# A change to a kernel

A Trainium2 kernel in raw Bass. Each change is traced through the code before it is run; then its result is given, and at the end why.

## The inputs

From the reference program:

~~~python
D_MODEL = 1024
BATCH = 1
SEQ = 512
DEPTH = 2
GRID_W = 64
CTX_LEN = 256
N_MIXERS = 2
RET_HEADS = 4
RET_QK_DIM = D_MODEL // RET_HEADS
RET_V_DIM = 2 * D_MODEL // RET_HEADS
RET_CHUNK = 128
ROPE_BASE = 10000.0
NA_HEADS = 16
NA_HEAD_DIM = D_MODEL // NA_HEADS
NA_MAX_KH = 8
NA_KW = 16
FFN_DIM = 2816
CONV_W = 3
NORM_EPS = 1e-6
kernel_name = "hybrid_retention_natten_convffn_dit"
_drawn_inputs = setup_inputs
def setup_inputs(seed: int = 0) -> dict:
    key = jax.random.key(seed)
    ks = jax.random.split(key, 24)
    f32 = jnp.float32
    n_ret = (DEPTH + 1) // 2
    n_na = DEPTH // 2
    kh = min(NA_MAX_KH, SEQ // GRID_W)
    nrm = lambda k, shape, fan_in: jax.random.normal(k, shape, f32) * fan_in ** -0.5
    hk = RET_HEADS * RET_QK_DIM
    hv = RET_HEADS * RET_V_DIM
    dlog0 = jnp.asarray(np.log(-np.log(1.0 - 2.0 ** (-5.0 - np.arange(RET_HEADS)))).astype(np.float32))
    return {
        "x": jax.random.normal(ks[0], (BATCH, SEQ, D_MODEL), f32),
        "c": jax.random.normal(ks[1], (BATCH, D_MODEL), f32),
        "ctx": jax.random.normal(ks[2], (BATCH, CTX_LEN, D_MODEL), f32),
        "c_ctx": jax.random.normal(ks[3], (D_MODEL,), f32),
        "ada_w": nrm(ks[4], (DEPTH, D_MODEL, 6 * D_MODEL), D_MODEL),
        "ada_b": 0.02 * jax.random.normal(ks[5], (DEPTH, 6 * D_MODEL), f32),
        "norm1_w": 1.0 + 0.02 * jax.random.normal(ks[6], (DEPTH, D_MODEL), f32),
        "norm2_w": 1.0 + 0.02 * jax.random.normal(ks[7], (DEPTH, D_MODEL), f32),
        "ret_w_in": nrm(ks[8], (n_ret, D_MODEL, 2 * hk + 2 * hv), D_MODEL),
        "ret_decay_fwd": dlog0[None] + 0.01 * jax.random.normal(ks[9], (n_ret, RET_HEADS), f32),
        "ret_decay_bwd": dlog0[None] + 0.01 * jax.random.normal(ks[10], (n_ret, RET_HEADS), f32),
        "ret_w_out": nrm(ks[11], (n_ret, hv, D_MODEL), hv),
        "na_w_qkv": nrm(ks[12], (n_na, D_MODEL, 3 * D_MODEL), D_MODEL),
        "na_rpb": 0.02 * jax.random.normal(ks[13], (n_na, NA_HEADS, 2 * kh - 1, 2 * NA_KW - 1), f32),
        "na_w_out": nrm(ks[14], (n_na, D_MODEL, D_MODEL), D_MODEL),
        "ffn_w_up": nrm(ks[15], (DEPTH, D_MODEL, 2 * FFN_DIM), D_MODEL),
        "ffn_conv_w": nrm(ks[16], (DEPTH, CONV_W, 2 * FFN_DIM), CONV_W),
        "ffn_conv_b": 0.02 * jax.random.normal(ks[17], (DEPTH, 2 * FFN_DIM), f32),
        "ffn_w_down": nrm(ks[18], (DEPTH, FFN_DIM, D_MODEL), FFN_DIM),
        "final_norm_w": 1.0 + 0.02 * jax.random.normal(ks[19], (D_MODEL,), f32),
    }
def setup_inputs(seed=0):
    import zlib
    import numpy as np
    out = dict(_drawn_inputs(seed))
    spreads = {}
    factors = {'norm1_w': 2.852,
     'norm2_w': 3.109,
     'na_rpb': 49.229,
     'ffn_conv_b': 3.662,
     'final_norm_w': 7.915}
    for name, (base, spread) in spreads.items():
        noise = np.random.default_rng([zlib.crc32(name.encode()), seed]).standard_normal(out[name].shape)
        drawn = base * np.exp(spread * noise) if base else spread * noise
        out[name] = __import__('jax').numpy.asarray(drawn.astype(out[name].dtype))
    for name, factor in factors.items():
        out[name] = (out[name] * factor).astype(out[name].dtype)
    return out
~~~

## The kernel

This version passes the check below. Parts that the changes do not touch are left out, as marked.

~~~python
from contextlib import ExitStack, contextmanager
import numpy as np
import concourse.bass as bass
from concourse import mybir
F32 = mybir.dt.float32
F32R = mybir.dt.float32r
ALU = mybir.AluOpType
ACT = mybir.ActivationFunctionType
P = 128
D = 1024
KC = D // P
LAT, CTX = 512, 256
TOK = LAT + CTX
ROWS, COLS = LAT // 64, 64
EPS = 1e-6
RH, RQK, RV = 4, 256, 512
VC = RV // P
TT = TOK // P
NH, ND, NKW = 16, 64, 16
NP = NH // 2
QB = 4
F = 2816
FC = F // P
GROUPS = (8, 8, 6)
UP_ADA, FIRST_ADA, DOWN_ADA = (1, 1, 1), (3, 3, 2), (2, 2, 2)
# ... lines 26 to 32 stand in the diff
OUT_ORDER = [(m, n) for m in range(4) for n in range(NP - 1)] + [(m, NP - 1) for m in range(4)]
OUT_ORDER += [(m, n) for m in range(4, KC) for n in range(NP)]
SMALL = (("cond", 16), ("norm_w", 40), ("ada_b", 96), ("dlog", 8), ("cos_r", 8), ("sin_r", 8),
         ("cos_c", 64), ("sin_c", 64), ("conv", 2 * FC * 8), ("ident", P))
NSMALL = sum(n for _, n in SMALL)
# ... lines 38 to 42 left out
    def up(self, k=1):
        self.n += k
        return self.now()
# ... lines 46 to 58 left out
class AccLine:
# ... lines 60 to 66 left out
        before = self.taken[i].now()
# ... lines 68 to 70 left out
        got = self.next(counted)
        self.turn = turn
        return got
    def steps_at(self, tiles0, tiles1):
        return [(self.full, tiles0 + tiles1), (self.taken[0], tiles0), (self.taken[1], tiles1)]
# ... lines 76 to 82 stand in the diff
            return ctx.enter_context(nc.semaphore(name))
        def sb(name, shape, dt=F32, stack=ctx):
            return stack.enter_context(nc.sbuf_tensor(name, shape, dt))
        with ExitStack() as part:
            x = sb("x", [P, KC, TOK], stack=part)
        pt_hi = sb("pt_hi", [P, TT, QB * P], F32R)
        pt_lo = sb("pt_lo", [P, TT, QB * P], F32R)
        h_hi = sb("h_hi", [P, KC, TOK], F32R)
        h_lo = sb("h_lo", [P, KC, TOK], F32R)
        raw = [sb(f"raw{i}", [P, D]) for i in range(2)]
        w_hi = [sb(f"w_hi{i}", [P, D], F32R) for i in range(2)]
        w_lo = [sb(f"w_lo{i}", [P, D], F32R) for i in range(2)]
        small = sb("small", [P, NSMALL])
        mod = sb("mod", [P, 2, 48, 2])
        norm_a = sb("norm_a", [P, KC, 2])
        silu_c = sb("silu_c", [P, KC, 2])
        nothing = sb("nothing", [P, 1])
        ones = sb("ones", [P, P])
        ss = sb("ss", [P, TOK])
        S = [sb(f"scratch{i}", [P, 1024 if i == 3 else 896]) for i in range(4)]
        mod_new = sb("mod_new", [P, 8, 2])
        lift = sb("lift", [P, KC])
        rms = sb("rms", [P, 8])
        at, cols = 0, {}
        for name, n in SMALL:
            cols[name] = small[:, at:at + n]
            at += n
        cond = cols["cond"].rearrange("p (k c) -> p k c", c=2)
        norm_w = cols["norm_w"].rearrange("p (n k) -> p n k", k=KC)
        ada_b = cols["ada_b"].rearrange("p (l j) -> p l j", l=2)
        conv = cols["conv"].rearrange("p (l f c) -> p l f c", l=2, c=8)
        ident = cols["ident"]
        with ExitStack() as stage:
            ada_raw = sb("ada_raw", [P, D], stack=stage)
# ... lines 117 to 122 stand in the diff
                vg_hi = sb("vg_hi", [P, VC * TOK], F32R, part)
                vg_lo = sb("vg_lo", [P, VC * TOK], F32R, part)
                vo = sb("vo", [P, VC, TOK], stack=part)
                p_hi = [sb(f"p_hi{i}", [P, LAT], F32R, part) for i in range(2)]
                p_lo = [sb(f"p_lo{i}", [P, LAT], F32R, part) for i in range(2)]
                dist = sb("dist", [P, 896], stack=part)
                near = sb("near", [P, 896], stack=part)
                far = sb("far", [P, 640], stack=part)
                logs = sb("logs", [P, RH, 8], stack=part)
                head_logs = sb("head_logs", [P, 8], stack=part)
            with ExitStack() as part:
                act_hi = sb("act_hi", [P, 8, TOK], F32R, part)
                act_lo = sb("act_lo", [P, 8, TOK], F32R, part)
# ... lines 136 to 141 left out
        with ExitStack() as stage:
# ... lines 143 to 147 left out
            nv_hi = sb("nv_hi", [P, TT, 2, P], F32R, stage)
            nv_lo = sb("nv_lo", [P, TT, 2, P], F32R, stage)
            prob = [sb(f"prob{a}", [P, TILES[a][1] * P + CTX], stack=stage) for a in range(QB)]
            bias = [sb(f"bias{i}", [P, 3, LAT], stack=stage) for i in range(2)]
            no_hi = sb("no_hi", [P, NP, LAT], F32R, stage)
            no_lo = sb("no_lo", [P, NP, LAT], F32R, stage)
            top = sb("top", [P, 2, 8], stack=stage)
        spare1, spare3 = [z[:, :] for z in spare1], [z[:, :] for z in spare3]
        spare2 = [z[:, 4:6, :].rearrange("p a t -> p (a t)") for z in (no_hi, no_lo)]
        acc = [ctx.enter_context(nc.psum_tensor(f"acc{i}", [P, 2 * LAT], F32)) for i in range(2)]
# ... lines 158 to 164 stand in the diff
        x_loaded = [sem(f"x_loaded{i}") for i in range(4)]
# ... lines 166 to 173 stand in the diff
        vec_step = sem("vec_step")
        sq_done, sq_added = sem("sq_done"), sem("sq_added")
        x_half, sq_half, spread_half = sem("x_half"), sem("sq_half"), sem("spread_half")
        sums_done, root_done, roots_ready, spread_done = sem("sums_done"), sem("root_done"), sem("roots_ready"), sem("spread_done")
        norm_t, h_hi_done, h_lo_done = sem("norm_t"), sem("h_hi_done"), sem("h_lo_done")
        dist_ready, decay_exp = sem("dist_ready"), sem("decay_exp")
        v_used, v_full, v_hi_done, v_lo_done = sem("v_used"), sem("v_full"), sem("v_hi_done"), sem("v_lo_done")
        rope_done, qk_hi_done, qk_lo_done = sem("rope_done"), sem("qk_hi_done"), sem("qk_lo_done")
        p_hi_done, p_lo_done, pv_done, o_taken = sem("p_hi_done"), sem("p_lo_done"), sem("pv_done"), sem("o_taken")
        gate_mul, gate_hi, gate_lo = sem("gate_mul"), sem("gate_hi"), sem("gate_lo")
        conv_done, silu_done, act_mul = sem("conv_done"), sem("silu_done"), sem("act_mul")
        act_hi_done, act_lo_done = sem("act_hi_done"), sem("act_lo_done")
        rel_in, bias_done, parked = sem("rel_in"), sem("bias_done"), sem("parked")
        x_back = [sem("x_back0"), sem("x_back1")]
        n_hi_done = sem("n_hi_done")
        s_full, s_taken, max_done, exp_done = sem("s_full"), sem("s_taken"), sem("max_done"), sem("exp_done")
        prob_done, pt_hi_done = sem("prob_done"), sem("pt_hi_done")
        npv_done, no_taken = sem("npv_done"), sem("no_taken")
        q_full, q_taken, out_used = sem("q_full"), sem("q_taken"), sem("out_used")
        x_ready, x_out = sem("x_ready"), sem("x_out")
# ... lines 194 to 197 left out
        def value_groups(first):
            a0 = [(4 + j, acc[0][:, j * LAT:(j + 1) * LAT]) for j in range(2)]
            if not first:
                return a0, [], [(t, o_ps[:, t, :]) for t in range(4)]
            return a0, [(j, acc[1][:, j * LAT:(j + 1) * LAT]) for j in range(2)], [(t, o_ps[:, t, :]) for t in (2, 3)]
        def score_place(i, c0, n):
            at = (i % 2) * LAT + c0
            return acc[1][:, at:at + n]
        block = ctx.enter_context(nc.Block())
        @block.sync
        def _(sp):
# ... lines 209 to 216 stand in the diff
                if k in (0, 2):
                    sp.dma_start(raw[k // 2][:, :], weights[k // 2, :, :]).then_inc(raw_in[k // 2], 16)
            with sp.Fori(1, CHUNKS // 2) as i:
                for slot in range(2):
                    sp.wait_ge(lo_split, i * 2 + (slot - 1))
                    sp.dma_start(raw[slot][:, :], weights[bass.ds(i * 2 + slot, 1), :, :].rearrange("a p n -> p (a n)"))\
                      .then_inc(raw_in[slot], 16)
            for k in range(KC):
                sp.wait_ge(x_ready, k + 1)
                sp.dma_start(out[:, k, :], x[:, k, 0:LAT]).then_inc(x_out, 16)
            sp.wait_ge(x_out, 16 * KC)
        @block.gpsimd
        def _(pool):
# ... lines 230 to 236 stand in the diff
                pool.dma_start(ada_raw[:, :], ada[bass.ds(i, 1), :, :].rearrange("a p n -> p (a n)")).then_inc(ada_in, 16)
            pool.wait_ge(norm_t, 2 * KC + 1)
            pool.dma_start(masks[:, :, :], masks_in).then_inc(masks_loaded, 16)
            zeros = [nv_hi[:, :, :, :].bitcast(F32), nv_lo[:, :, :, :].bitcast(F32)] + [prob[a][:, :] for a in range(QB)]
            zeros += [bias[i][:, :, :] for i in range(2)]
            for z in zeros:
                nc.gpsimd.memset(z, 0.0).then_inc(set_up, 1)
            pool.wait_ge(norm_t, 3 * KC)
            pool.dma_start(park, x[:, :, 0:LAT]).then_inc(parked, 16)
            rels, biases, taken = Tally(), Tally(), Tally()
            def load_rel(c, hh):
                pool.dma_start(rel[hh][:, :], bias_in[bass.ds(c * 2 + hh, 1), :, :].rearrange("a p n -> p (a n)"))\
# ... lines 249 to 271 left out
            pool.dma_start(x[:, 0:4, 0:LAT], park[:, 0:4, :]).then_inc(x_back[0], 16)
            pool.dma_start(x[:, 4:KC, 0:LAT], park[:, 4:KC, :]).then_inc(x_back[1], 16)
        @block.tensor
        def _(pe):
            A = AccLine()
            chunk, diags, halves = Tally(), Tally(), Tally()
            squares_added, h_split, p_split, gates_split, act_split = (Tally() for _ in range(5))
# ... lines 279 to 298 left out
            def product(tile, w, blocks, hi, lo, parts, ready=None):
                last = len(blocks) - 1
                for n, b in enumerate(blocks):
                    if ready is not None:
                        ready(n)
                    for m, (wt, mv) in enumerate(((w[0], hi), (w[0], lo), (w[1], hi))):
                        for c0, cn, _ in parts:
                            mm = nc.tensor.matmul(tile[:, c0:c0 + cn], wt[:, b * P:(b + 1) * P], mv[:, n, c0:c0 + cn],
                                                  start=(n == 0 and m == 0), stop=(n == last and m == 2))
                mm.then_inc(acc_full, 1)
            def project(hi, lo, parts, ready=None):
                w = next_chunk()
# ... lines 311 to 339 stand in the diff
                mm.then_inc(shift_made, 1)
            def token_sums(n, width):
                pe.wait_ge(sq_added, squares_added.up(n))
                for t in range(width // P):
                    mm = nc.tensor.matmul(sums[:, 2 * t:2 * t + 2], ss[:, t * P:(t + 1) * P], ones[:, 0:2], start=True, stop=True)
                mm.then_inc(sums_done, 1)
            def spread_roots(parts, twice=False):
                pe.wait_ge(roots_ready, diags.up())
                for t in range((parts[-1][0] + parts[-1][1]) // P):
                    mm = nc.tensor.matmul(spread[:, t * P:(t + 1) * P], rms[:, t:t + 1].to_broadcast([P, P]), ident,
                                          start=True, stop=True)
                    if twice and t == LAT // P - 1:
                        mm.then_inc(spread_half, 1)
                mm.then_inc(spread_done, 1)
            def idle(n, what=None, place=None):
                what = ident if what is None else what
                for _ in range(n):
                    nc.tensor.matmul(o_ps[:, 2, 0:P] if place is None else place, what, what, start=True, stop=True)
# ... lines 358 to 361 left out
            def final_sums(width, ends=False):
# ... lines 363 to 365 left out
                pe.wait_ge(sq_added, squares_added.up(KC) - 1)
                for t in range(width // P):
                    mm = nc.tensor.matmul(sums[:, 2 * t:2 * t + 2], ss[:, t * P:(t + 1) * P], ones[:, 0:2],
                                          start=(t == 0), stop=False)
                mm.then_inc(sq_added, 1)
                keep_busy(4)
                pe.wait_ge(sq_half, halves.up())
                for t in range(width // P):
                    if t == half // P:
                        pe.wait_ge(sq_done, squares_added.now())
                    mm = nc.tensor.matmul(sums[:, 2 * t:2 * t + 2], S[1][:, t * P:(t + 1) * P], ones[:, 0:2],
                                          start=False, stop=(t == width // P - 1))
                mm.then_inc(sums_done, 1)
            def project_two(parts, ready, spare, tiles=None):
# ... lines 380 to 383 left out
                for n in range(KC):
                    ready(n)
                    for tile, w in jobs:
                        for m, (wt, mv) in enumerate(((w[0], h_hi), (w[0], h_lo), (w[1], h_hi))):
                            for c0, cn, _ in parts:
                                mm = nc.tensor.matmul(tile[:, c0:c0 + cn], wt[:, n * P:(n + 1) * P], mv[:, n, c0:c0 + cn],
                                                      start=(n == 0 and m == 0), stop=(n == KC - 1 and m == 2))
                        if n == KC - 1:
                            mm.then_inc(acc_full, 1)
            def h_ready(first):
                return lambda n: pe.wait_ge(h_lo_done, first + n + 1)
# ... lines 395 to 404 left out
            def token_values(first, ready):
                groups = value_groups(first)
                open_at(0)
                if first:
                    open_at(1)
                for s in range(4):
                    wh, wl = next_chunk()
                    for d in range(2):
                        k, last = 2 * s + d, s == 3 and d == 1
                        if ready is not None:
                            ready(k)
                        for group, full in zip(groups, (acc_full, acc_full, v_full)):
                            for t, tile in group:
                                for m, (hs, ws) in enumerate(((h_hi, wh), (h_lo, wh), (h_hi, wl))):
                                    mm = nc.tensor.matmul(tile, hs[:, k, t * P:(t + 1) * P], ws[:, d * RV:(d + 1) * RV],
# ... lines 420 to 432 stand in the diff
                    pe.wait_ge(acc_taken[1], before)
                    pe.wait_ge(qk_lo_done, qk_split.up(4))
                elif i > 1:
                    pe.wait_ge(acc_taken[1], before - 1)
                for k0, q0, qn, c0, _, _, _ in BLOCKS[i]:
                    tile = score_place(i, c0, qn)
                    for d in range(2):
                        for m, (kt, q_left) in enumerate(((qk_hi, qk_hi), (qk_hi, qk_lo), (qk_lo, qk_hi))):
                            mm = nc.tensor.matmul(tile, kt[:, d, k0:k0 + P], q_left[:, 2 + d, q0:q0 + qn],
                                                  start=(d == 0 and m == 0), stop=(d == 1 and m == 2))
                mm.then_inc(acc_full, 1)
            def values(i):
                context = i == 6
                pe.wait_ge(p_lo_done, p_split.up())
                for vc in range(VC):
                    tile = acc[0][:, vc * CTX:(vc + 1) * CTX] if context else o_ps[:, vc, :]
                    for n, (_, _, qn, p0, _, _, t) in enumerate(BLOCKS[i]):
                        c0 = t * RV + vc * P
                        for m, (vt, pt) in enumerate(((vg_hi, p_hi), (vg_hi, p_lo), (vg_lo, p_hi))):
                            mm = nc.tensor.matmul(tile, vt[:, c0:c0 + P], pt[i % 2][:, p0:p0 + qn],
                                                  start=((context or i == 0) and n == 0 and m == 0),
                                                  stop=(i >= 5 and n == len(BLOCKS[i]) - 1 and m == 2))
                mm.then_inc(acc_full if context else pv_done, 1)
# ... lines 456 to 458 left out
            def head_attention(first):
# ... lines 460 to 465 left out
                pe.wait_ge(v_lo_done, v_split.up(2 if first else 4))
# ... lines 467 to 478 left out
            def out_projection(final=False):
# ... lines 480 to 483 left out
                if final:
                    w = next_chunk()
                    tiles = []
                    for n0, n1 in ((0, VC - 1), (VC - 1, VC)):
                        pe.wait_ge(gate_lo, gates_split.up(n1 - n0))
                        for m in range(2):
                            if n0 == 0:
                                tiles.append(open_acc())
                            for n in range(n0, n1):
                                for p, (wt, mv) in enumerate(((w[0], hi), (w[0], lo), (w[1], hi))):
                                    for c0, cn, _ in PARTS:
                                        mm = nc.tensor.matmul(tiles[m][:, c0:c0 + cn], wt[:, (m * VC + n) * P:(m * VC + n + 1) * P],
# ... lines 496 to 703 left out
        def _(act):
# ... lines 705 to 707 left out
            squares_added, normed, dists, ropes, p_split, value_steps, o_left = (Tally() for _ in range(7))
            gated_chunks, gates_split, convs, products, decays = Tally(), Tally(), Tally(), Tally(), Tally()
            v_chunks, v_ends, x_halves = Tally(), Tally(), Tally()
            def split(spare=None):
                r = raw_slot[0]
                raw_slot[0] = 1 - r
                if spare is None:
                    i = slot[0]
                    slot[0] = 1 - i
                act.wait_ge(raw_in[r], raws[r].up(16))
                nc.scalar.activation(w_hi[i][:, :] if spare is None else spare[0], raw[r][:, :], ACT.Copy).then_inc(hi_split, 1)
# ... lines 719 to 726 left out
            def squares(src, n, width, loaded=None):
                for k in range(n):
                    if loaded is not None and k % 2 == 0:
                        act.wait_ge(loaded[k // 2], 16)
                    if k >= 2:
                        act.wait_ge(sq_added, squares_added.now() + k - 1)
                    nc.scalar.activation(S[k % 2][:, 0:width], src[:, k, 0:width], ACT.Square).then_inc(sq_done, 1)
                squares_added.up(n)
            def load_root():
                nc.scalar.activation(nothing[:, :], ones[:, 0:1], ACT.Sqrt)
            def root(n, width, loaded=False):
                if not loaded:
                    load_root()
                act.wait_ge(sums_done, roots.up())
                t = width // P
                nc.scalar.activation(rms[:, 0:t], sums[:, 0:2 * t].rearrange("p (t c) -> p t c", c=2)[:, :, 0],
                                     ACT.Sqrt, bias=EPS, scale=1.0 / n).then_inc(root_done, 1)
# ... lines 744 to 746 left out
            def final_square(i, after, m0, j, width, place=None):
                act.wait_ge(acc_taken[i], after)
                act.wait_ge(sq_added, squares_added.up() - 2)
                xm = x[:, bass.ds(m0 + j, 1), 0:width].rearrange("p a t -> p (a t)")
                nc.scalar.activation(S[j % 2 if place is None else place][:, 0:width], xm, ACT.Square)\
                  .then_inc(sq_done, 1)
            def last_square(i, after, width):
                half = LAT if width == TOK else LAT // 2
                act.wait_ge(sq_added, squares_added.up() - 2)
                act.wait_ge(x_half, x_halves.up())
                nc.scalar.activation(S[1][:, 0:half], x[:, KC - 1, 0:half], ACT.Square).then_inc(sq_half, 1)
# ... lines 758 to 770 stand in the diff
                        ins = nc.scalar.activation(S[k % 2][:, c0:c0 + cn], S[2 + k % 2][:, c0:c0 + cn], ACT.Identity,
                                                   scale=norm_a[:, k, c:c + 1], bias=mod[:, 0, k, c:c + 1])
# ... lines 773 to 778 stand in the diff
                        value_split()
            def norm(layer, shift, parts):
                width = TOK if len(parts) > 1 else LAT
                root(D, width, True)
                for k in range(KC):
                    act.wait_ge(norm_t, normed.up())
                    for c0, cn, c in parts:
                        ins = nc.scalar.activation(h_hi[:, k, c0:c0 + cn], S[2 + k % 2][:, c0:c0 + cn], ACT.Identity,
                                                   bias=mod[:, layer, shift + k, c:c + 1])
                    ins.then_inc(h_hi_done, 1)
            def key_hi(j):
                i, tile = wait_full()
                nc.scalar.activation(qk_hi[:, j, LAT:TOK], tile[:, LAT:TOK], ACT.Copy).then_inc(qk_hi_done, 1)
                split()
                act.wait_ge(rope_done, ropes.up())
                nc.scalar.activation(qk_hi[:, j, 0:LAT], S[2][:, 0:LAT], ACT.Copy).then_inc(qk_hi_done, 1)
# ... lines 795 to 801 left out
            def take_values(first):
                for group, n in zip(value_groups(first), (0, 1, None)):
# ... lines 804 to 807 left out
                    for t, tile in group:
                        nc.scalar.activation(vg_hi[:, t * RV:(t + 1) * RV], tile, ACT.Copy).then_inc(v_hi_done, 1)
# ... lines 810 to 825 left out
            def decay_tables():
                act.wait_ge(dist_ready, dists.up())
                nc.scalar.activation(near[:, :], S[0][:, :], ACT.Exp, scale=head_logs[:, 0:1]).then_inc(decay_exp, 1)
                nc.scalar.activation(S[1][:, :], S[1][:, :], ACT.Exp, scale=head_logs[:, 1:2]).then_inc(decay_exp, 1)
# ... lines 830 to 835 left out
            def gate(g, i, tile):
                nc.scalar.activation(S[2 + g % 2][:, 0:TOK], tile[:, 0:TOK], ACT.Silu).then_inc(acc_taken[i], 1)
# ... lines 838 to 878 left out
            def ffn(layer, parts, ends):
                width = parts[-1][0] + parts[-1][1]
                def inner(f, splits, spare=None):
                    nc.scalar.activation(nothing[:, :], silu_c[:, 0, 0:1], ACT.Silu)
                    for j in range(2):
# ... lines 884 to 888 left out
                        for c0, cn, c in parts:
                            ins = nc.scalar.activation(u[j][:, c0 + c + 1:c0 + c + 1 + cn], tile[:, c0:c0 + cn], ACT.Copy)
                        ins.then_inc(acc_taken[i], 1)
# ... lines 892 to 895 left out
                    nc.scalar.activation(S[2][:, 0:w], S[0][:, 0:w], ACT.Silu).then_inc(silu_done, 1)
# ... lines 897 to 900 left out
                    nc.scalar.activation(act_hi[:, bass.ds(f, 1), 0:width].rearrange("p a t -> p (a t)"),
                                         S[3][:, 0:width], ACT.Copy).then_inc(act_hi_done, 1)
                for n, size in enumerate(GROUPS):
# ... lines 904 to 923 left out
                    if last:
                        for m in range(2):
# ... lines 926 to 930 left out
                            if m:
                                last_square(t, after, width)
                            else:
                                final_square(t, after, 6, m, width)
                            if not ends and m == 0:
# ... lines 936 to 944 stand in the diff
            head_front(True)
            head_attention(True)
            steps = [(raws[0], 128), (raws[1], 128), (squares_added, VC), (dists, 1), (decays, 4), (ropes, 4), (p_split, 7)]
            steps += [(value_steps, 6), (o_left, 1), (gated_chunks, 4), (gates_split, 4), (v_chunks, 3), (v_ends, 1)]
            with turns(act, RH - 1, A.steps_at(*HEAD_A) + [(roots, 1)] + steps):
# ... lines 950 to 970 left out
            def exps(i):
# ... lines 972 to 976 left out
                nc.scalar.activation(prob[a][:, c0:c0 + wn], S[i % 2][:, 0:wn], ACT.Exp, bias=top[:, i % 2, 1:2],
                                     accum_out=top[:, i % 2, 2:3])
                nc.scalar.activation(prob[a][:, c1:c1 + CTX], S[i % 2][:, wn:wn + CTX], ACT.Exp, bias=top[:, i % 2, 1:2],
                                     accum_out=top[:, i % 2, 3:4]).then_inc(exp_done, 1)
# ... lines 981 to 991 left out
            def take_values():
                _, tile = wait_at(1)
                nc.scalar.activation(S[2][:, 0:TOK], tile[:, 0:TOK], ACT.Copy).then_inc(acc_taken[1], 1)
                split()
            def take_keys(i, hh, full, splits=1):
                if hh == 0:
                    act.wait_ge(acc_full, full)
                for half in range(2):
                    nc.scalar.activation(nk_hi[half * ND:(half + 1) * ND, hh, :], acc[i][hh * ND:(hh + 1) * ND, 0:TOK],
                                         ACT.Copy).then_inc(n_hi_done, 1)
# ... lines 1002 to 1076 left out
        def _(dve):
            A = AccLine()
            hi_splits, slot, raw_slot = Tally(), [0], [0]
            h_split, ada_loads, own_steps, squares_made, h_hi_made, ada_made = (Tally() for _ in range(6))
# ... lines 1081 to 1083 left out
            def step(ins):
                ins.then_inc(vec_step, 1)
                dve.wait_ge(vec_step, own_steps.up())
            def split(spare=None):
                r = raw_slot[0]
                raw_slot[0] = 1 - r
                if spare is None:
                    i = slot[0]
                    slot[0] = 1 - i
                hi, lo = (w_hi[i][:, :], w_lo[i][:, :]) if spare is None else spare
                dve.wait_ge(hi_split, hi_splits.up())
                nc.vector.tensor_tensor(lo, raw[r][:, :], hi.bitcast(F32), ALU.subtract).then_inc(lo_split, 1)
# ... lines 1096 to 1102 left out
            def add_squares(n, width):
                for k in range(n):
                    dve.wait_ge(sq_done, squares_made.up())
                    if k == 0:
                        ins = nc.vector.tensor_copy(ss[:, 0:width], S[0][:, 0:width])
                    else:
                        dve.wait_ge(sq_added, squares_made.now() - 1)
                        ins = nc.vector.tensor_tensor(ss[:, 0:width], ss[:, 0:width], S[k % 2][:, 0:width], ALU.add)
                    ins.then_inc(sq_added, 1)
            def add_square(j, width):
                dve.wait_ge(sq_done, squares_made.up())
                dve.wait_ge(sq_added, squares_made.now() - 1)
                nc.vector.tensor_tensor(ss[:, 0:width], ss[:, 0:width], S[j][:, 0:width], ALU.add).then_inc(sq_added, 1)
            def one_over(width):
                t = width // P
                dve.wait_ge(root_done, roots.up())
                nc.vector.reciprocal(rms[:, 0:t], rms[:, 0:t]).then_inc(roots_ready, 1)
            def rooted():
# ... lines 1121 to 1169 stand in the diff
                split()
                normed.up(KC)
                h_split.up(KC)
            def start_logs():
                dve.wait_ge(set_up, 2)
                dve.wait_ge(logs_done, 1)
                step(nc.vector.tensor_scalar(logs[:, :, 0:2], logs[:, :, 0:2], -1.0, None, ALU.mult))
                nc.vector.tensor_scalar(logs[:, :, 2:3], logs[:, :, 0:1], 512.0, None, ALU.mult)
                nc.vector.tensor_scalar(logs[:, :, 3:4], logs[:, :, 1:2], -1.0, None, ALU.mult)
                nc.vector.tensor_scalar(logs[:, :, 4:5], logs[:, :, 1:2], 256.0, None, ALU.mult)
                step(nc.vector.memset(logs[:, :, 5:8], 0.0))
            def ada_step(j, waste, conds=2):
                dve.wait_ge(ada_in, ada_loads.up(16))
# ... lines 1183 to 1185 left out
                nc.vector.tensor_tensor_reduce(ada_raw[:, :], ada_raw[:, :], silu_rows[:, 0, :], 1.0, 0.0, ALU.mult, ALU.add,
                                               mod_new[:, j, 0:1]).then_inc(ada_used, 1)
                ada_made.up()
            def take_ada(layer, j, n, conds=2):
                dve.wait_ge(ada_used, ada_made.now())
# ... lines 1191 to 1193 left out
            def norm(layer, which, shift, parts, by_column):
# ... lines 1195 to 1205 left out
                def scaled(k):
                    for c0, cn, c in parts:
# ... lines 1208 to 1213 left out
                        ins = nc.vector.scalar_tensor_tensor(o, a, norm_a[:, k, c:c + 1], b, ALU.mult, ALU.mult)
                    ins.then_inc(norm_t, 1)
                scaled(0)
                scaled(1)
                for k in range(KC):
                    dve.wait_ge(norm_t, normed.up())
                    dve.wait_ge(h_hi_done, h_hi_made.up())
                    for c0, cn, c in parts:
                        ins = nc.vector.scalar_tensor_tensor(h_lo[:, k, c0:c0 + cn], S[2 + k % 2][:, c0:c0 + cn],
                                                             mod[:, layer, shift + k, c:c + 1],
                                                             h_hi[:, k, c0:c0 + cn].bitcast(F32), ALU.add, ALU.subtract)
                    ins.then_inc(h_lo_done, 1)
                    if k + 2 < KC:
                        dve.wait_ge(h_lo_done, h_split.up())
# ... lines 1228 to 1712 left out
    for first in (0, 16, 48):
# ... lines 1714 to 1726 left out
def kernel(**inputs):
# ... lines 1728 to 1731 left out
    x_in = np.ascontiguousarray(by_feature(tokens).transpose(0, 2, 1))
    weights = weight_stream(a["ret_w_in"][0], a["ret_w_out"][0], a["na_w_qkv"][0], a["na_w_out"][0],
                            a["ffn_w_up"], a["ffn_w_down"])
    ada = np.ascontiguousarray(a["ada_w"].transpose(0, 2, 1)).reshape(96, P, D)
    turned = tiled(a["ada_w"][0, :, :D]).reshape(KC, P, D)
    ada_first = np.stack([z for k in range(KC) for z in (ada[KC + k], turned[k] if k in PE_SHIFTS else ada[k])])
    norm_w = np.stack([a["norm1_w"][0], a["norm1_w"][1], a["norm2_w"][0], a["norm2_w"][1], a["final_norm_w"]])
    taps = np.concatenate([a["ffn_conv_w"], a["ffn_conv_b"][:, None]], 1)
    taps = taps.reshape(2, 4, 2, FC, P).transpose(4, 0, 3, 2, 1)
    cos_r, sin_r, cos_c, sin_c = rope_tables()
    parts = {
        "cond": by_feature(np.stack([a["c"][0], a["c_ctx"]])).transpose(0, 2, 1),
        "norm_w": by_feature(norm_w),
        "ada_b": a["ada_b"].reshape(2, 48, P).transpose(2, 0, 1),
        "dlog": np.broadcast_to(np.stack([a["ret_decay_fwd"][0], a["ret_decay_bwd"][0]], 1)[None], (P, RH, 2)),
        "cos_r": cos_r, "sin_r": sin_r, "cos_c": cos_c, "sin_c": sin_c,
        "conv": taps, "ident": np.eye(P, dtype=np.float32),
# ... lines 1749 to 1755 stand in the diff
    park = nc.dram_tensor("park_dram", (P, KC, LAT), F32, kind="Internal").ap()
    out = nc.dram_tensor("out_dram", (P, KC, LAT), F32, kind="ExternalOutput").ap()
    backbone(nc, *aps, park, out)
    r = run_bass_kernel_spmd(nc, [{f"in_{n}_dram": v for n, v in arrays.items()}], core_ids=[0])
    y = r.results[0]["out_dram"]
    return np.ascontiguousarray(y.transpose(2, 1, 0)).reshape(1, LAT, D)
~~~

## The check

Each version is built for the chip and then run in the instruction-level simulator with its race detector on. The run must end, and the outputs must be finite and agree with the reference within bounds. A version can fail by a data race, a semaphore race, a deadlock, NaN or inf, wrong values, a read of memory that it has not written, or a refusal by the build. The simulator fills memory that was never written with NaN and refuses most reads of bytes that still belong to an earlier tile.

## Change 1, to the kernel above

~~~diff
--- before.py
+++ after.py
@@ -26,7 +26,8 @@
 OUT_SLOTS = 4
 CHUNKS = RH * (12 + OUT_SLOTS) + 2 * (2 * FC + 8 * len(GROUPS)) + 3 * NP + 8
 PARTS = ((0, LAT, 0), (LAT, CTX, 1))
-PE_SHIFTS = (1, 2, 4, 6, 7)
+PE_SHIFTS = (0, 1, 2, 7)
+POOL_ROWS = ((3, 1), (4, 1), (5, 1), (7, 0))
 WIN = ((0, 24), (8, 32), (24, 32), (40, 24))
 TILES = ((0, 2), (0, 3), (1, 3), (2, 2))
 MASKS = (0, 1, 1, 2)
@@ -76,7 +77,7 @@
     def steps(self, tiles, extra0=0):
         assert tiles % 2 == 0
         return [(self.full, tiles + extra0), (self.taken[0], tiles // 2 + extra0), (self.taken[1], tiles // 2)]
-def backbone(nc, x_in, weights, ada_first, ada, cond_rows, small_in, bias_in, masks_in, park, out):
+def backbone(nc, x_in, weights, ada_first, ada, small_in, bias_in, masks_in, park, out):
     ctx = ExitStack()
     with ctx:
         def sem(name):
@@ -117,6 +118,9 @@
             silu_rows = sb("silu_rows", [P, 2, D], stack=stage)
             with ExitStack() as part:
                 ada_start = [sb(f"ada_start{k}", [P, 2, D], stack=part) for k in range(KC)]
+                row_mul = [sb("row_mul0", [P, D], stack=part)]
+                sb("kept_for_dist", [P, 896], stack=part)
+                row_mul.append(sb("row_mul1", [P, D], stack=part))
             with ExitStack() as part:
                 qk_hi = sb("qk_hi", [P, 4, TOK], F32R, part)
                 qk_lo = sb("qk_lo", [P, 4, TOK], F32R, part)
@@ -158,7 +162,8 @@
         o_ps = ctx.enter_context(nc.psum_tensor("o_ps", [P, VC, LAT], F32))
         sums = o_ps[:, 3, 0:2 * TT]
         spread = o_ps[:, 0:2, :].rearrange("p a t -> p (a t)")
-        shifts = [o_ps[:, n % 2, 2 * n:2 * n + 2] for n in range(len(PE_SHIFTS))]
+        shifts = [o_ps[:, (n + 2) % 4, 2 * n:2 * n + 2] for n in range(len(PE_SHIFTS))]
+        row_sums = head_logs[:, :].rearrange("p (r c) -> p r c", c=2)
         acc_full = sem("acc_full")
         acc_taken = [sem("acc_taken0"), sem("acc_taken1")]
         const_in, masks_loaded = sem("const_in"), sem("masks_loaded")
@@ -166,8 +171,9 @@
         raw_in = [sem("raw_in0"), sem("raw_in1")]
         hi_split, lo_split = sem("hi_split"), sem("lo_split")
         ada_start_in = [sem(f"ada_start_in{k}") for k in range(KC)]
-        rows_in, ada_in, ada_used = sem("rows_in"), sem("ada_in"), sem("ada_used")
-        rows_done, logs_done, start_rows = sem("rows_done"), sem("logs_done"), sem("start_rows")
+        ada_in, ada_used = sem("ada_in"), sem("ada_used")
+        rows_made, rows_done, logs_done = sem("rows_made"), sem("rows_done"), sem("logs_done")
+        rows_mul, rows_summed, rows_ready = sem("rows_mul"), sem("rows_summed"), sem("rows_ready")
         shift_made, shift_taken, spread_copied, h_made = sem("shift_made"), sem("shift_taken"), sem("spread_copied"), sem("h_made")
         set_up = sem("set_up")
         cond_done = sem("cond_done")
@@ -209,8 +215,6 @@
             sp.dma_start(small[:, :], small_in).then_inc(const_in, 16)
             for i in range(4):
                 sp.dma_start(x[:, 2 * i:2 * i + 2, :], x_in[:, 2 * i:2 * i + 2, :]).then_inc(x_loaded[i], 16)
-            for c in range(2):
-                sp.dma_start(silu_rows[:, c, :], cond_rows[c, :].partition_broadcast(P)).then_inc(rows_in, 16)
             for k in range(KC):
                 sp.dma_start(ada_start[k][:, :, :], ada_first[2 * k:2 * k + 2, :, :].rearrange("a p n -> p a n"))\
                   .then_inc(ada_start_in[k], 16)
@@ -230,7 +234,29 @@
             nc.gpsimd.memset(ones[:, :], 1.0).then_inc(set_up, 1)
             nc.gpsimd.iota(dist[:, :], pattern=[[1, 896]], base=-384, channel_multiplier=-1,
                            allow_small_or_imprecise_dtypes=True).then_inc(set_up, 1)
-            pool.wait_ge(start_rows, 1)
+            def rooted_x(k):
+                if k >= 2:
+                    pool.wait_ge(h_made, k - 1)
+                nc.gpsimd.tensor_tensor(S[2 + k % 2][:, 0:TOK], x[:, k, :], ss[:, :], ALU.mult).then_inc(norm_t, 1)
+            def row(r):
+                k, which = POOL_ROWS[r]
+                place = ada_start[k][:, which, :]
+                pool.wait_ge(ada_start_in[k], 16)
+                if r >= 2:
+                    pool.wait_ge(rows_summed, 2 * r - 3)
+                nc.gpsimd.tensor_tensor(row_mul[r % 2][:, :], place, silu_rows[:, 1, :], ALU.mult).then_inc(rows_mul, 1)
+                nc.gpsimd.tensor_tensor(place, place, silu_rows[:, 0, :], ALU.mult).then_inc(rows_mul, 1)
+            pool.wait_ge(rows_done, 2)
+            pool.wait_ge(spread_copied, 1)
+            for k in range(3):
+                rooted_x(k)
+            for r in range(3):
+                row(r)
+                rooted_x(r + 3)
+            row(3)
+            rooted_x(6)
+            rooted_x(7)
+            pool.wait_ge(h_lo_done, KC)
             pool.dma_start(ada_raw[:, :], ada[0, :, :]).then_inc(ada_in, 16)
             with pool.Fori(1, 80) as i:
                 pool.wait_ge(ada_used, i)
@@ -311,29 +337,40 @@
                 product(open_acc(), w, range(KC), hi, lo, parts, ready)
             def start():
                 pe.wait_ge(set_up, 1)
-                idle(16, ones[:, :])
+                idle(8, ones[:, :])
                 pe.wait_ge(const_in, 16)
-                for k in range(2, KC):
+                pe.wait_ge(cond_done, 1)
+                for c in range(2):
+                    for k in range(KC):
+                        mm = nc.tensor.matmul(acc[c][:, k * P:(k + 1) * P], silu_c[:, k, c:c + 1].to_broadcast([P, P]), ident,
+                                              start=True, stop=True)
+                mm.then_inc(rows_made, 1)
+                for k in range(4, 6):
                     pe.wait_ge(sq_added, k)
-                    idle(3)
-                token_sums(KC, TOK)
-                idle(4)
+                    idle(2)
+                first_sums()
+                idle(3)
                 pe.wait_ge(root_done, 1)
-                idle(4)
+                idle(1)
                 spread_roots(PARTS)
-                idle(5)
-                pe.wait_ge(cond_done, 1)
-                shift_row(1)
-                idle(4)
-                shift_row(2)
-                idle(12)
+                pe.wait_ge(rows_done, 2)
+                for k in PE_SHIFTS[:3]:
+                    shift_row(k)
+                    idle(3, None, acc[0][:, 0:P])
+            def first_sums():
+                pe.wait_ge(sq_added, squares_added.up(KC) - 2)
+                for n, z in enumerate((ss, S[2], S[3])):
+                    if n:
+                        pe.wait_ge(sq_done, KC - 2 + n)
+                    for t in range(TT):
+                        mm = nc.tensor.matmul(sums[:, 2 * t:2 * t + 2], z[:, t * P:(t + 1) * P], ones[:, 0:2],
+                                              start=(n == 0 and t == 0), stop=(n == 2 and t == TT - 1))
+                    mm.then_inc(sq_added if n < 2 else sums_done, 1)
             def shift_row(k):
                 n = PE_SHIFTS.index(k)
                 pe.wait_ge(ada_start_in[k], 16)
-                if n == 0:
+                if n == 2:
                     pe.wait_ge(spread_copied, 1)
-                elif n > 1:
-                    pe.wait_ge(shift_taken, n - 1)
                 for j in range(KC):
                     mm = nc.tensor.matmul(shifts[n], ada_start[k][:, 1, j * P:(j + 1) * P], silu_c[:, j, :],
                                           start=(j == 0), stop=(j == KC - 1))
@@ -420,13 +457,10 @@
                                                           start=(k == 0 and m == 0), stop=(last and m == 2))
                             if last and group:
                                 mm.then_inc(full, 1)
-                        if first and k == 4:
-                            idle(9, None, o_ps[:, 0, P:2 * P])
-                            shift_row(PE_SHIFTS[4])
+                        if first and k == 3:
+                            shift_row(PE_SHIFTS[3])
                     if s < 3:
                         mm.then_inc(v_used, 1)
-                    if first and s < 2:
-                        shift_row(PE_SHIFTS[2 + s])
             def scores(i):
                 _, _, before, _ = A.next_at(1)
                 if i == 0:
@@ -758,13 +792,19 @@
                 act.wait_ge(acc_taken[i], after)
                 nc.scalar.activation(S[1][:, half:width], x[:, KC - 1, half:width], ACT.Square).then_inc(sq_done, 1)
             def start_norm():
+                split()
                 act.wait_ge(spread_done, 1)
                 nc.scalar.activation(ss[:, :], spread[:, 0:TOK], ACT.Copy).then_inc(spread_copied, 1)
                 nc.scalar.activation(logs[:, :, 0:2], cols["dlog"].rearrange("p (h c) -> p h c", c=2), ACT.Exp)\
                   .then_inc(logs_done, 1)
-                split()
+                def sum_row(r):
+                    k, which = POOL_ROWS[r]
+                    for n, z in enumerate((row_mul[r % 2][:, :], ada_start[k][:, which, :])):
+                        act.wait_ge(rows_mul, 2 * r + 1 + n)
+                        nc.scalar.activation(z, z, ACT.Copy, accum_out=row_sums[:, r, 1 - n:2 - n]).then_inc(rows_summed, 1)
                 for k in range(KC):
                     act.wait_ge(norm_t, normed.up())
+                    act.wait_ge(rows_ready, k + 1)
                     if k >= 2:
                         act.wait_ge(h_lo_done, k - 1)
                     for c0, cn, c in PARTS:
@@ -773,6 +813,10 @@
                     ins.then_inc(h_made, 1)
                     act.wait_ge(h_made, k + 1)
                     nc.scalar.activation(h_hi[:, k, :], S[k % 2][:, 0:TOK], ACT.Copy).then_inc(h_hi_done, 1)
+                    if k in (2, 3, 4):
+                        sum_row(k - 2)
+                    if k == 6:
+                        sum_row(3)
                     if k == 1:
                         split()
                     elif k in (3, 5, 7):
@@ -936,9 +980,13 @@
                                 split(spare2)
             act.wait_ge(const_in, 16)
             nc.scalar.activation(silu_c[:, :, :], cond, ACT.Silu).then_inc(cond_done, 1)
-            squares(x, KC, TOK, x_loaded)
-            act.wait_ge(rows_in, 32)
-            nc.scalar.activation(silu_rows[:, :, :], silu_rows[:, :, :], ACT.Silu).then_inc(rows_done, 1)
+            for k in range(KC):
+                if k % 2 == 0:
+                    act.wait_ge(x_loaded[k // 2], 16)
+                if k >= 4:
+                    act.wait_ge(sq_added, k - 3)
+                nc.scalar.activation(S[k % 4][:, 0:TOK], x[:, k, :], ACT.Square).then_inc(sq_done, 1)
+            squares_added.up(KC)
             act.wait_ge(set_up, 1)
             root(D, TOK)
             start_norm()
@@ -1121,49 +1169,63 @@
                 dve.wait_ge(spread_done, roots.now())
             def start_norm():
                 own_shift = lambda k: mod[:, 0, k, :]
-                def row(k, r, made):
+                def row(k, r, made, between=None):
                     place = ada_start[k][:, r, :]
                     step(nc.vector.tensor_tensor_reduce(ada_raw[:, :], place, silu_rows[:, 1, :], 1.0, 0.0, ALU.mult,
                                                         ALU.add, mod_new[:, made, 1:2]))
+                    if between is not None:
+                        between(TOK)
                     step(nc.vector.tensor_tensor_reduce(place, place, silu_rows[:, 0, :], 1.0, 0.0, ALU.mult, ALU.add,
                                                         mod_new[:, made, 0:1]))
-                def scale(k):
-                    dve.wait_ge(ada_start_in[k], 16)
-                    row(k, 0, k)
-                    made = nc.vector.tensor_scalar(norm_a[:, k, :], mod_new[:, k, :], lift[:, k:k + 1], norm_w[:, 0, k:k + 1],
-                                                   ALU.add, ALU.mult)
-                    if k == KC - 1:
-                        made.then_inc(start_rows, 1)
+                def norm_scale(k, made):
+                    nc.vector.tensor_scalar(norm_a[:, k, :], made, lift[:, k:k + 1], norm_w[:, 0, k:k + 1],
+                                            ALU.add, ALU.mult).then_inc(rows_ready, 1)
                 def shift(k):
                     if k in PE_SHIFTS:
                         n = PE_SHIFTS.index(k)
                         dve.wait_ge(shift_made, n + 1)
-                        nc.vector.tensor_scalar(own_shift(k), shifts[n], ada_b[:, 0, k:k + 1], None, ALU.add)\
-                          .then_inc(shift_taken, 1)
+                        nc.vector.tensor_scalar(own_shift(k), shifts[n], ada_b[:, 0, k:k + 1], None, ALU.add)
+                    elif (k, 1) in POOL_ROWS:
+                        r = POOL_ROWS.index((k, 1))
+                        dve.wait_ge(rows_summed, 2 * r + 2)
+                        nc.vector.tensor_scalar(own_shift(k), row_sums[:, r, :], ada_b[:, 0, k:k + 1], None, ALU.add)
                     else:
                         made = (k + KC // 2) % KC
                         row(k, 1, made)
                         nc.vector.tensor_scalar(own_shift(k), mod_new[:, made, :], ada_b[:, 0, k:k + 1], None, ALU.add)
-                def rooted_x(k):
-                    nc.vector.tensor_tensor(S[2 + k % 2][:, 0:TOK], x[:, k, :], ss[:, :], ALU.mult).then_inc(norm_t, 1)
                 def low(k):
                     dve.wait_ge(h_hi_done, h_hi_made.up())
                     nc.vector.tensor_tensor(h_lo[:, k, :], S[k % 2][:, 0:TOK], h_hi[:, k, :].bitcast(F32), ALU.subtract)\
                       .then_inc(h_lo_done, 1)
                 step(nc.vector.tensor_scalar(lift[:, :], ada_b[:, 0, KC:2 * KC], 1.0, None, ALU.add))
-                add_squares(KC, TOK)
-                dve.wait_ge(rows_done, 1)
-                scale(0)
-                one_over(TOK)
-                shift(0)
-                split()
-                dve.wait_ge(spread_copied, 1)
-                rooted_x(0)
-                for k in range(1, KC):
-                    scale(k)
+                for k in range(KC - 2):
+                    dve.wait_ge(sq_done, squares_made.up())
+                    if k == 0:
+                        ins = nc.vector.tensor_copy(ss[:, :], S[0][:, 0:TOK])
+                    else:
+                        dve.wait_ge(sq_added, k)
+                        ins = nc.vector.tensor_tensor(ss[:, :], ss[:, :], S[k % 4][:, 0:TOK], ALU.add)
+                    ins.then_inc(sq_added, 1)
+                squares_made.up(2)
+                dve.wait_ge(rows_made, 1)
+                for c in range(2):
+                    nc.vector.tensor_copy(silu_rows[:, c, :], acc[c][:, :]).then_inc(rows_done, 1)
+                dve.wait_ge(rows_done, 2)
+                for k in range(KC):
+                    if (k, 0) not in POOL_ROWS:
+                        dve.wait_ge(ada_start_in[k], 16)
+                        row(k, 0, k, one_over if k == 0 else None)
+                    if k == 0:
+                        split()
+                    else:
+                        low(k - 1)
                     shift(k)
-                    rooted_x(k)
-                    low(k - 1)
+                    if (k, 0) in POOL_ROWS:
+                        r = POOL_ROWS.index((k, 0))
+                        dve.wait_ge(rows_summed, 2 * r + 2)
+                        norm_scale(k, row_sums[:, r, :])
+                    else:
+                        norm_scale(k, mod_new[:, k, :])
                     if k in (2, 4, 6):
                         split()
                 low(KC - 1)
@@ -1749,7 +1811,7 @@
     }
     small = np.concatenate([np.ascontiguousarray(parts[n]).reshape(P, -1) for n, _ in SMALL], 1)
     arrays = {"x_in": x_in, "weights": weights, "ada_first": ada_first, "ada": ada[2 * KC:].copy(),
-              "cond_rows": np.stack([a["c"][0], a["c_ctx"]]), "small": np.ascontiguousarray(small),
+              "small": np.ascontiguousarray(small),
               "bias": relative(a["na_rpb"][0]), "masks": mask_tables()}
     nc = bacc.Bacc("TRN2", target_bir_lowering=False, num_devices=1)
     aps = [nc.dram_tensor(f"in_{n}_dram", v.shape, F32, kind="ExternalInput").ap() for n, v in arrays.items()]
~~~

### Trace

1. Hunks in order.
   - `PE_SHIFTS` becomes (0, 1, 2, 7). `POOL_ROWS` is new, and `cond_rows` is gone from the signature.
   - `row_mul` buffers and a spacer `kept_for_dist` follow `ada_start`.
   - `shifts` moves to bank `(n + 2) % 4` of `o_ps`. `row_sums` is a view of `head_logs`.
   - Semaphores: `rows_in`, `start_rows` out; `rows_made`, `rows_mul`, `rows_summed`, `rows_ready` in.
   - The SP loads of `silu_rows` are removed.
   - Pool now makes `rooted_x` and four product rows.
   - PE makes the broadcast rows in `acc`, does `first_sums`, three early shift rows, and the fourth in `token_values` at k == 3.
   - ACT sums rows with `accum_out`, waits for `rows_ready`, and squares into four scratches.
   - DVE adds six squares, copies the rows, and runs a new loop with `low(k - 1)` before `shift(k)`.
   - The host drops `cond_rows`.

2. Space and aliasing. Offsets from the start of the `ada_start` part: `ada_start` is 8*8192 = 65536 bytes, `row_mul0` 65536 to 69632, the spacer to 73216, `row_mul1` to 77312. In the overlaid part, qk is 24576, vg reaches 49152, vo 61440, the p buffers 69632, dist 73216, near 76800, far 79360, then logs to 79488 and head_logs. So `dist`, written early by iota, lies exactly under the spacer. `logs` and `head_logs` are beyond `row_mul1`. `row_mul` ends below the second part's end, so the stage need not grow.

3. `silu_rows`. PE waits for `cond_done` and `const_in`, then writes `acc[c][:, k*P:(k+1)*P]` from a broadcast column and `ident`. Out[m, n] is silu_c[n, k, c]. Eight blocks fill 1024 columns, and no column accumulates. DVE waits `rows_made` 1 and copies each row with `rows_done`; Pool, PE and DVE all wait for 2. The later idles into `acc[0]` stand behind `pe.wait_ge(rows_done, 2)`. The removed DMA leaves no `rows_in` waiter.

4. Squares. ACT k = 4 writes S[0] after `sq_added` 1; k = 6 writes S[2] after 3; k = 7 writes S[3] after 4. DVE adds k = 0 to 5. PE waits for 8 - 2 = 6, uses ss, then S[2] at `sq_done` 7 and S[3] at 8. Its two increments bring `sq_added` to 8. Could PE's increments satisfy a DVE or ACT wait early? They come only after 6, and the largest such wait is 5, so no. The start flag is on the first tile only: the Trainium skill's PSUM page says it clears the bank's bits, and the other columns then overwrite. The totals are right.

5. Pool rows. r = 2 reuses `row_mul[0]` after `rows_summed` 1, the first sum of row 0. r = 3 waits for 3, the first sum of row 1. `sum_row(r)` waits for `rows_mul` 2r+1 and 2r+2, and puts the `silu_rows[:, 1]` product into column 1. DVE waits 2r+2 before using `row_sums[:, r, :]`. Four rows of two fit `head_logs`' eight columns. All Pool operands are SBUF.

6. Does the ring of waits lock? For k = 3, DVE runs low(2), then wants `rows_summed` 2. ACT gives it after h_hi(2), which needs `rows_ready` 3. Pool's row(0) follows rooted_x(2), waiting `h_made` 1. Row(3) wants `rows_summed` 3, from ACT k = 3. At k = 7, shift(7) wants `shift_made` 4, which PE issues in `token_values` at k == 3 after h_lo 4; `norm_scale(7)` wants `rows_summed` 8, from ACT k = 6. Splits: ACT at start, 1, 3, 5, 7 and DVE at 0, 2, 4, 6 and after the loop stay paired. No cycle in the printed lines.

7. Scratch reuse. Pool writes S[2 + k%2] after `h_made` k-1; ACT writes S[k%2] after `h_lo_done` k-1. Pool's first write follows `spread_copied`, hence PE's reads of S[2] and S[3]. `ada_raw` is refilled only after `h_lo_done` KC, behind every DVE row. These close.

8. Shift banks. n = 0 is bank 2 columns 0:2; n = 1 is bank 3 columns 2:4; n = 2 is bank 0 columns 4:6; n = 3 is bank 1 columns 6:8. `sums` is in bank 3, read by ACT before `root_done`, and the shift rows come after that wait. Banks 0 and 1 hold `spread`; n = 2 waits `spread_copied`, and n = 3 is later still. So the writes are safe against earlier readers.

9. Who writes those banks next, before DVE has read them? `value_groups(True)` returns `[(t, o_ps[:, t, :]) for t in (2, 3)]`, so `token_values` fills banks 2 and 3 whole. Before the change the shifts were in banks 0 and 1, outside these tiles. `shift_taken`, which told PE of a read, has also been removed.

10. By hand for n = 0. DVE k = 0: row, split, shift(0) reading bank 2, norm_scale(0), which gives `rows_ready` 1. ACT makes h(0) after it, and low(0) follows. PE's wait on h_lo 1 therefore covers this read.

11. By hand for n = 1. DVE k = 1: row(1, 0), `low(k - 1)` = low(0), bringing `h_lo_done` to 1, then `shift(k)` reading `shifts[1]` = `o_ps[:, 3, 2:4]`. PE's `ready(0)`, if it is the printed `h_ready` form, waits only for 1. It then issues 6 matmuls into acc[0], 6 into acc[1], 3 into bank 2 and 3 into bank 3, the first with start at k = 0. Nothing makes PE wait for DVE's bank-3 read: `shift_made` runs the other way, and `lo_split` 1 was given at DVE k = 0. The old order had shift(k) before low(k - 1); the new order reverses it.

12. Could another wait close this? `open_at` concerns `acc_taken`, which no printed line ties to shift(1). The fourth shift row follows the k = 3 matmuls. The call passing `ready` is left out. It cannot demand all of h, since shift row 7 is issued inside the loop; a stronger first count is not shown. In time the read probably comes before the sixteenth matmul, so the value may be right, but no semaphore orders it. The skill's PSUM page wants PSUM guarded by bank and quadrant, and PE and DVE use the same bank here.

13. For n = 2, DVE reads bank 0 at k = 2, and `token_values` writes no bank 0. n = 3 in bank 1 is likewise untouched until the values are done. Only n = 1 is exposed.

14. Weighing: sums, rows, aliasing and waits close. The unordered pair is DVE's read of `shifts[1]` in bank 3 against PE's first value matmul into `o_ps[:, 3, :]`. Its order rests on timing alone in the printed lines. The forecast is a race report, with the remaining doubt on the unseen `ready` argument and on how the detector treats pairs that do not meet in time.

Verdict before the run: it fails with a data race (chance of passing: 35 in 100).

### Result

The version failed with a data race.

~~~text
PsumBankConflict: PSUM bank conflict (core 0): PE WRITE(o_ps) and the earlier DVE READ(o_ps) both use PSUM bank 7, partitions 0-31, and nothing orders them: the earlier instruction is DVE instruction #23 and engine PE is only synchronized with DVE instructions through #22.
Prior Instruction I-7330 : DVE TensorScalarPtr wait:S[shift_made]>=2 out=[dt.float32@mod_set+2:[[192, 128], [1, 2]]] in=[dt.float32@o_ps_set+1538:[[2048, 128], [1, 2]], dt.float32@small_set+57:[[784, 128], [1, 1]]] op0=AluOpType.add reverse0=False op1=AluOpType.bypass reverse1=False apply_transpose=False is_tensor_scalar_addr=False is_scalar_tensor_tensor=False is_tensor_tensor_scan=False negate_second_output=False 
Current Instruction I-355 :  PE Matmult out=[dt.float32@o_ps_set+1536:[[2048, 128], [1, 512]]] in=[dt.float32r@w_hi0_set:[[1024, 128], [1, 512]], dt.float32r@h_hi_set+384:[[6144, 128], [1, 128]]] start_tensor_calc=True stop_tensor_calc=False tile_size=(128, 128) tile_position=(0, 0) 
~~~

## Trying a fix

Step 11 found it: DVE #23 is the read of `shifts[1]` at `o_ps` 1538, the PE matmul writes from 1536, and `low(0)` signals before that read. The repair must put the read ahead of that signal; reading before `low(k - 1)` does so for every shift.

~~~diff
--- before.py
+++ after.py
@@ -1218,7 +1218,7 @@
                     if k == 0:
                         split()
-                    else:
+                    shift(k)
+                    if k > 0:
                         low(k - 1)
-                    shift(k)
                     if (k, 0) in POOL_ROWS:
                         r = POOL_ROWS.index((k, 0))
~~~

The bank 3 read now precedes `h_lo_done` 1, which PE likely awaits before its first value matmul. Deadlock is the new risk: shifts 3, 4 and 5 wait for row sums made after `h_lo_done` 1, 2 and 3, already given, and shift 7 needs only 4. No count or space changes. Left-out waits and a second, hidden fault remain as doubt. Chance of passing: 87 in 100.

The patched version passed the check.

The run confirms the repair; the patched version was not run on a chip. It cures the fault: `shift(1)` now reads before `low(0)` signals. It gives up running `low(k - 1)` while `shift(k)` still waits for its input. "The repair must put the read ahead of that signal" is too strong: a semaphore that PE waits on after the read would also do, and so would bank 1 for `shifts[1]`, if its shift row also waited for `spread_copied`, since banks 0 and 1 hold `spread`. The forecast's "shift 7 needs only 4" guesses at the left-out `ready` argument.

## Why change 1 failed

The Trainium skill's PSUM page decides the case: accesses by two engines to one bank and quadrant need a semaphore between them, even at different columns. Before the change two things protected the reads: the shifts lay in banks 0 and 1, outside the value tiles, and `shift(k)` ran before `low(k - 1)`.

On a chip nothing orders the pair either. If the two met, the PSUM page gives `PSUM_COLLISION` and wrong reads, and a late read would take value sums as a shift.

The trace in hindsight. Step 11 decided it, with the bank map of steps 8 and 9. Step 10, which finds the read of `shifts[0]` covered, and step 13, which leaves only n = 1 exposed, hold too. Steps 11 and 12 rested on an unseen `ready` argument; the result settles that it asks for no DVE work later than `low(0)` before that matmul. It also settles that the detector reports pairs that lack an order. The trace named no second fault, and the patched version showed none.

To carry over. When a change moves a small PSUM result to another bank or reorders a consumer's loop, list every later access to that whole bank by another engine in the same quadrants, and check that it waits, directly or through a chain of waits, for an increment on the read itself or on a later compute instruction or drain of the reading engine (not on a trailing nop), and not for one before the read.
